# A change to a kernel

A Trainium2 kernel in Tile. Each change is traced through the code before it is run; then its result is given, and at the end why.

## The inputs

From the reference program:

~~~python
D_MODEL = 2048
BATCH = 1
SEQ = 512
DEPTH = 1
CHUNK = 64
MIX_WIDTH = D_MODEL
POOL_WIDTH = MIX_WIDTH // 2
POOL_WINDOWS = (2, 4, 8, 16)
POOL_GROUP = POOL_WIDTH // len(POOL_WINDOWS)
HGRN_WIDTH = MIX_WIDTH - POOL_WIDTH
HGRN_HEAD_DIM = 128
HGRN_HEADS = HGRN_WIDTH // HGRN_HEAD_DIM
IN_WIDTH = POOL_WIDTH + 4 * HGRN_WIDTH
D_FF = 4 * D_MODEL
EPS = 1e-6
kernel_name = "hybrid_pool_hgrn2_sandwich_block"
_drawn_inputs = setup_inputs
def setup_inputs(seed: int = 0) -> dict:
    key = jax.random.key(seed)
    ks = jax.random.split(key, 16)
    f32 = jnp.float32
    nrm = lambda k, s, sc: jax.random.normal(k, s, f32) * sc
    gain = lambda k, s: 1.0 + 0.05 * jax.random.normal(k, s, f32)
    return {
        "x": jax.random.normal(ks[0], (BATCH, SEQ, D_MODEL), f32),
        "w_in": nrm(ks[1], (DEPTH, D_MODEL, IN_WIDTH), D_MODEL ** -0.5),
        "pool_w": nrm(ks[2], (DEPTH, len(POOL_WINDOWS), POOL_GROUP, POOL_GROUP), POOL_GROUP ** -0.5),
        "pool_b": nrm(ks[3], (DEPTH, len(POOL_WINDOWS), POOL_GROUP), 0.02),
        "pool_scale": gain(ks[4], (DEPTH, POOL_WIDTH)),
        "lb_logits": nrm(ks[5], (DEPTH + 1, HGRN_WIDTH), 0.5),
        "hgrn_norm_w": gain(ks[6], (DEPTH, HGRN_WIDTH)),
        "w_out": nrm(ks[7], (DEPTH, MIX_WIDTH, D_MODEL), MIX_WIDTH ** -0.5),
        "norm_mix_pre": gain(ks[8], (DEPTH, D_MODEL)),
        "norm_mix_post": gain(ks[9], (DEPTH, D_MODEL)),
        "norm_mlp_pre": gain(ks[10], (DEPTH, D_MODEL)),
        "norm_mlp_post": gain(ks[11], (DEPTH, D_MODEL)),
        "w_mlp_in": nrm(ks[12], (DEPTH, D_MODEL, D_FF), D_MODEL ** -0.5),
        "w_mlp_out": nrm(ks[13], (DEPTH, D_FF, D_MODEL), D_FF ** -0.5),
    }
def setup_inputs(seed=0):
    import zlib
    import numpy as np
    out = dict(_drawn_inputs(seed))
    spreads = {}
    factors = {'pool_b': 5.34}
    for name, (base, spread) in spreads.items():
        noise = np.random.default_rng([zlib.crc32(name.encode()), seed]).standard_normal(out[name].shape)
        drawn = base * np.exp(spread * noise) if base else spread * noise
        out[name] = __import__('jax').numpy.asarray(drawn.astype(out[name].dtype))
    for name, factor in factors.items():
        out[name] = (out[name] * factor).astype(out[name].dtype)
    return out
~~~

## The kernel

This version passes the check below. Parts that the changes do not touch are left out, as marked.

~~~python
from contextlib import ExitStack
import concourse.bass as bass
import concourse.tile as tile
from concourse import mybir
from concourse.masks import make_identity
from concourse._compat import with_exitstack
F32 = mybir.dt.float32
F32R = mybir.dt.float32r
U32 = mybir.dt.uint32
AF = mybir.ActivationFunctionType
ALU = mybir.AluOpType
AX = mybir.AxisListType
PSUM = bass.MemoryType.PSUM
P = 128
T = 512
NT = T // P
D = 2048
DFF = 8192
HW = 1024
EPS = 1e-6
PAD = 16
LEVELS = (1, 2, 4, 8, 16, 32, 64)
# ... lines 23 to 41 left out
):
# ... lines 43 to 50 left out
    const = ctx.enter_context(tc.tile_pool(name="const", bufs=1))
    small = ctx.enter_context(tc.tile_pool(name="small", bufs=2))
    pairs = ctx.enter_context(tc.tile_pool(name="pairs", bufs=6))
    wraw = ctx.enter_context(tc.tile_pool(name="wraw", bufs=2))
    wspl = ctx.enter_context(tc.tile_pool(name="wspl", bufs=2))
    dram = ctx.enter_context(tc.tile_pool(name="dram", bufs=1, space=bass.MemoryType.DRAM))
    psg_pool = tc.tile_pool(name="psg", bufs=4, space=PSUM)
    psg = psg_pool.__enter__()
    pss_pool = tc.tile_pool(name="pss", bufs=4, space=PSUM)
    pss = pss_pool.__enter__()
    x2_dram = dram.tile([T, D], F32, name="x2_dram")
    h1_dram = dram.tile([DFF // 512, 2, P, 4, 256], F32, name="h1_dram")
    ident = const.tile([P, P], F32, name="ident")
    make_identity(nc, ident)
    ones = const.tile([P, P], F32, name="ones")
    nc.gpsimd.memset(ones, 1.0)
    ones_r = const.tile([P, P], F32R, name="ones_r")
    nc.vector.tensor_copy(ones_r, ones)
    masks = {}
    for m in LEVELS[:-2]:
        nb = 64 // m
        mk = const.tile([P, nb, m], F32, name=f"mask{m}")
# ... lines 73 to 79 left out
    for w in (2, 4, 8, 16):
        e = const.tile([P, w], F32, name=f"edge{w}")
# ... lines 82 to 84 left out
    NV = 56
    vrows = const.tile([NV, P], F32, name="vrows")
    prow = const.tile([16, P], F32, name="prow")
    nc.sync.dma_start(prow, norm_mix_pre[0].rearrange("(r c) -> r c", c=P))
    eps_t = const.tile([P, 1], F32, name="eps_t")
    nc.vector.memset(eps_t, EPS)
    warm = const.tile([P, 1], F32, name="warm")
# ... lines 92 to 102 left out
    vec = const.tile([P, NV], F32, name="vec")
    def vcol(nm, i):
        return vec[:, voff[nm] + i:voff[nm] + i + 1]
    def vcols(nm, n):
        return vec[:, voff[nm]:voff[nm] + n]
    def rsqrt_tiny(dst, m_ap, n):
        s = small.tile([P, n], F32, name="rs_s")
        nc.scalar.activation(out=s, in_=m_ap, func=AF.Sqrt)
        nc.vector.reciprocal(out=dst, in_=s)
        t = small.tile([P, n], F32, name="rs_t")
        nc.vector.tensor_tensor(out=t, in0=dst, in1=dst, op=ALU.mult)
        nc.vector.tensor_tensor(out=t, in0=t, in1=m_ap, op=ALU.mult)
        nc.vector.tensor_scalar(out=t, in0=t, scalar1=-0.5, scalar2=1.5, op0=ALU.mult, op1=ALU.add)
        nc.vector.tensor_tensor(out=dst, in0=dst, in1=t, op=ALU.mult)
    def mean_eps(dst, ss, n):
        nc.vector.tensor_scalar(out=dst, in0=ss, scalar1=1.0 / n, scalar2=EPS, op0=ALU.mult, op1=ALU.add)
    def row_bcast(dst, col):
        dg = small.tile([P, NT, P], F32, tag="junk", name="rb_dg")
        nc.vector.tensor_tensor(out=dg, in0=ident.unsqueeze(1).to_broadcast([P, NT, P]),
                                in1=col.unsqueeze(2).to_broadcast([P, NT, P]), op=ALU.mult)
        yield 2
        ps = pss.tile([P, T], F32, tag="s", name="rb_ps")
        nc.tensor.matmul(ps, ones, dg.rearrange("p a b -> p (a b)"), start=True, stop=True)
        nc.scalar.copy(out=dst, in_=ps)
    class Clock:
        def __init__(self):
            self.tasks = []
        def add(self, gen, wait=0):
            self.tasks.append([wait, gen])
        def tick(self):
            for tk in list(self.tasks):
                if tk[0] > 0:
                    tk[0] -= 1
                if tk[0] == 0:
                    try:
                        tk[0] = next(tk[1])
                    except StopIteration:
                        self.tasks.remove(tk)
        def drain(self):
            while self.tasks:
                self.tick()
    clock = Clock()
    wlist = []
    wtiles = {}
    wnext = {"dma": 0, "split": 0}
    behind = {"dma": [], "split": []}
    def w_dma(pieces=1):
        g = w_dma_gen(pieces)
        if pieces > 1:
            return g
        next(g, None)
    def w_dma_gen(pieces):
# ... lines 155 to 161 left out
        raw = wraw.tile([P, 4, 512], F32, tag="raw", name=f"wr{i}")
# ... lines 163 to 168 left out
    def w_split_gen(pieces):
# ... lines 170 to 176 left out
        hi = wspl.tile([P, 4, 512], F32R, tag="hi", name=f"wh{i}")
        lo = wspl.tile([P, 4, 512], F32R, tag="lo", name=f"wl{i}")
# ... lines 179 to 187 left out
    def w_split(pieces=2):
        for _ in w_split_gen(pieces):
            pass
    def new_pair(nm):
        t = pairs.tile([P, 2, 4, 512], F32R, tag="pp", name=nm)
        return t[:, 0], t[:, 1]
    unit_no = [0]
    late = {}
    def take_unit():
        i = unit_no[0]
        unit_no[0] += 1
        while wnext["split"] <= i:
            w_split()
            w_dma()
        return wtiles.pop(i)
    def block(bank, act, w, j, w_stationary, first, last, kts=range(4)):
        (ah, al), (wh, wl) = act, w
        js = slice(j * P, (j + 1) * P)
        for kt in kts:
# ... lines 207 to 215 left out
    def new_banks(name):
        return [psg.tile([P, 512], F32, tag="g", name=f"{name}_{j}") for j in range(4)]
    def gemm_group(name, acts, w_stationary, evac, feeder=None, merge=0, during=None):
        banks = None
        n = len(acts)
        for ui in range(n - merge):
            act = acts[ui]
            if banks is None:
                banks = new_banks(name)
            if feeder and ui == 0:
# ... lines 226 to 229 left out
                for kt in range(4):
# ... lines 231 to 238 left out
                    for j in range(4):
                        block(banks[j], act, w, j, w_stationary, True, n == 1, kts=(kt,))
                    clock.tick()
                    if kt == 2:
                        next(sp, None)
# ... lines 244 to 250 left out
            for j in range(4):
                block(banks[j], act, w, j, w_stationary, ui == 0, ui == n - 1)
                if ui == n - 1:
                    evac(j, banks[j])
                if feeder and ui < n - 1:
                    feeder(ui + 1, j)
                if j < 2:
                    next(sp, None)
                    if j == 1:
                        w_dma()
                clock.tick()
        if merge:
            ws = []
# ... lines 264 to 270 left out
            for j in range(4):
                for k in range(merge):
                    ui = n - merge + k
                    block(banks[j], acts[ui], ws[k], j, w_stationary, ui == 0, ui == n - 1)
                    if ui == n - 1:
                        evac(j, banks[j])
                    clock.tick()
                    if during:
                        during(j, k)
# ... lines 280 to 288 left out
    NC = DFF // 512
    xT = [new_pair(f"xT{u}") for u in range(4)]
    ss_x = const.tile([P, NT, 4], F32, name="ss_x")
    rstd1 = const.tile([P, NT], F32, name="rstd1")
    rbc = const.tile([P, T], F32, name="rbc")
    hg = tc.tile_pool(name="hg", bufs=1)
    hgp = hg.__enter__()
    xts = []
    for u in range(4):
        xt = hgp.tile([P, NT, 512], F32, tag=("Q", "K", "V", "ST")[u], name=f"xt{u}")
# ... lines 299 to 309 left out
    def keep_warm(n):
        ps = pss.tile([P, P], F32, tag="s", name="warm_ps")
        for _ in range(n):
            nc.tensor.matmul(ps, ident, ones, start=True, stop=True)
    keep_warm(6)
    npre = const.tile([P, 16], F32, name="npre")
    pps = pss.tile([P, 512], F32, tag="s", name="pps")
    nc.tensor.transpose(out=pps[:, :16], in_=prow, identity=ident[:16, :16])
    nc.vector.tensor_copy(npre, pps[:, :16])
    def vec_task():
        vps = pss.tile([P, 512], F32, tag="s", name="vps")
        nc.tensor.transpose(out=vps[:, :NV], in_=vrows, identity=ident[:NV, :NV])
        nc.vector.tensor_copy(vec, vps[:, :NV])
        yield 1
    def feed(pair, kt, srcs, gain):
        ph, pl = pair
        ps = pss.tile([P, 512], F32, tag="s", name="fps")
        for t in range(NT):
            nc.tensor.transpose(out=ps[:, t * P:(t + 1) * P], in_=srcs[t], identity=ident)
        nc.scalar.activation(out=ph[:, kt, :], in_=ps, func=AF.Copy, scale=gain)
        nc.vector.scalar_tensor_tensor(out=pl[:, kt, :], in0=ps, scalar=gain, in1=ph[:, kt, :].bitcast(F32),
                                       op0=ALU.mult, op1=ALU.subtract)
    def feed_x(u, kt):
        feed(xT[u], kt, [xts[u][:, t, kt * P:(kt + 1) * P] for t in range(NT)], npre[:, u * 4 + kt:u * 4 + kt + 1])
    def norm1_task():
        for u in range(4):
            for t in range(NT):
                junk = small.tile([P, 512], F32, tag="junk", name="junk")
                nc.scalar.activation(out=junk, in_=xts[u][:, t, :], func=AF.Square,
                                     accum_out=ss_x[:, t, u:u + 1])
            yield 1
        ssr = small.tile([P, NT], F32, name="ssr")
        nc.vector.tensor_reduce(out=ssr, in_=ss_x, axis=AX.X, op=ALU.add)
        mean_eps(ssr, ssr, D)
        rsqrt_tiny(rstd1, ssr, NT)
        yield from row_bcast(rbc, rstd1)
    lbv = const.tile([P, 8], F32, name="lbv")
    nomlb = const.tile([P, 8], F32, name="nomlb")
    omlb = const.tile([P, 8], F32, name="omlb")
    def lower_bound_task():
        mx = small.tile([P, 8], F32, name="lb_mx")
        e0 = small.tile([P, 8], F32, name="lb_e0")
        e1 = small.tile([P, 8], F32, name="lb_e1")
# ... lines 353 to 364 left out
    def pool_chunk(c, tags):
        st = {}
        UW = PAD + T
        def evac(j, bank):
            if j == 0:
                st["U"] = hgp.tile([P, 4, UW], F32, tag=tags[0], name=f"pu{c}")
                nc.gpsimd.memset(st["U"][:, :, 0:PAD], 0.0)
                st["pw"] = hgp.tile([P, 2, 2, 256], F32, tag="ST", name=f"pw{c}")
                nc.sync.dma_start(st["pw"], pool_w[0, 2 * c:2 * c + 2].rearrange("g (ct p) o -> p g ct o", p=P))
            nc.vector.tensor_tensor(out=st["U"][:, j, PAD:], in0=bank, in1=rbc, op=ALU.mult)
        def task():
            U = st["U"]
            A = hgp.tile([P, 4, UW], F32, tag=tags[1], name=f"pa{c}")
            B = hgp.tile([P, 4, UW], F32, tag=tags[2], name=f"pb{c}")
            def add(dst, src, sh, lo, sl):
                nc.vector.tensor_tensor(out=dst[:, sl, lo:], in0=src[:, sl, lo:], in1=src[:, sl, lo - sh:UW - sh],
                                        op=ALU.add)
            def diff(g, w, s):
                sl = slice(2 * g, 2 * g + 2)
                nc.vector.tensor_tensor(out=s[:, sl, PAD:PAD + w], in0=s[:, sl, PAD:PAD + w],
                                        in1=edge[w].unsqueeze(1).to_broadcast([P, 2, w]), op=ALU.mult)
                nc.vector.scalar_tensor_tensor(out=s[:, sl, PAD:], in0=s[:, sl, PAD:], scalar=1.0 / w,
                                               in1=U[:, sl, PAD:], op0=ALU.mult, op1=ALU.subtract)
            lo2, hi2 = slice(0, 2), slice(2, 4)
            pw = hgp.tile([P, 2, 2, 2, 256], F32R, tag="K", name=f"ps{c}")
# ... lines 390 to 392 left out
            def split(g, sl, s):
                nc.scalar.copy(out=dh[:, sl], in_=s[:, sl, PAD:])
                nc.vector.tensor_tensor(out=dl[:, sl], in0=s[:, sl, PAD:], in1=dh[:, sl].bitcast(F32), op=ALU.subtract)
# ... lines 396 to 419 left out
            for g, (w, s) in enumerate(ws):
                for o in range(2):
                    ps = pss.tile([P, 512], F32, tag="s", name="pps")
# ... lines 423 to 436 left out
    class Hgrn:
        def __init__(self, c):
            self.c = c
        def evac_f(self, j, bank):
            if j == 0:
                self.F = hgp.tile([P, 4, T], F32, tag="F", name=f"F{self.c}")
            nc.vector.tensor_tensor(out=self.F[:, j, :], in0=bank, in1=rbc, op=ALU.mult)
        def gates(self):
            self.K = hgp.tile([P, 4, T], F32, tag="K", name=f"K{self.c}")
# ... lines 446 to 456 left out
        def evac_q(self, j, bank):
            if j == 0:
                self.Q = hgp.tile([P, 4, T], F32, tag="Q", name=f"Q{self.c}")
            nc.vector.tensor_tensor(out=self.Q[:, j, :], in0=bank, in1=rbc, op=ALU.mult)
            if j == 0:
                clock.add(chain(self.scores, self.states), 0)
        def evac_v(self, t, bank):
            if t == 0:
                self.V = hgp.tile([P, NT, 512], F32, tag="V", name=f"V{self.c}")
            nc.scalar.activation(out=self.V[:, t, :], in_=bank, func=AF.Copy, scale=rstd1[:, t:t + 1])
        def evac_g(self, t, bank):
            if t == 0:
                self.G = hgp.tile([P, NT, 512], F32, tag="K", name=f"G{self.c}")
            nc.scalar.activation(out=self.G[:, t, :], in_=bank, func=AF.Sigmoid, scale=rstd1[:, t:t + 1])
        def scores(self):
            F, Q, K = self.F, self.Q, self.K
            self.ST = hgp.tile([P, 4, NT, P], F32, tag="ST", name=f"ST{self.c}")
            sc = hgp.tile([P, 2, 2, 512], F32R, tag="V", name=f"sc{self.c}")
            def col_products(i, a, b):
                pr = small.tile([P, 512], F32, tag="junk", name="pr")
                nc.vector.tensor_tensor(out=pr.rearrange("p (h x) -> p h x", h=a.shape[1]), in0=a, in1=b, op=ALU.mult)
                nc.scalar.copy(out=sc[:, i, 0], in_=pr)
                nc.vector.tensor_tensor(out=sc[:, i, 1], in0=pr, in1=sc[:, i, 0].bitcast(F32), op=ALU.subtract)
            def col_sums(i):
                ps = pss.tile([P, 512], F32, tag="s", name="cps")
                nc.tensor.matmul(ps, ones_r, sc[:, i, 0], start=True, stop=False)
                nc.tensor.matmul(ps, ones_r, sc[:, i, 1], start=False, stop=True)
                return ps
            def diag(h):
                nc.vector.tensor_tensor(out=self.ST[:, h], in0=col_sums(h % 2).rearrange("p (w t) -> p w t", t=P),
                                        in1=ident.unsqueeze(1).to_broadcast([P, NT, P]), op=ALU.mult)
            def halves(x, hp, k):
                return x[:, 2 * hp:2 * hp + 2].rearrange("p h (b two) -> p h b two", two=2)[:, :, :, k]
# ... lines 490 to 503 left out
        def level(self, m, hp):
            nb = 64 // m
            hs = slice(2 * hp, 2 * hp + 2)
            Q, K = self.Q[:, hs], self.K[:, hs]
            ps = pss.tile([P, 2, NT, nb, m], F32, tag="s", name="lps")
# ... lines 509 to 518 left out
        def decay(self, m, hp):
            hs = slice(2 * hp, 2 * hp + 2)
            NB = 2 * T // (2 * m)
            Qv, Kv, Fv = (x[:, hs].rearrange("p h (b two i) -> p (h b) two i", two=2, i=m)
                          for x in (self.Q, self.K, self.F))
            nc.vector.tensor_tensor(out=Qv[:, :, 1, :], in0=Qv[:, :, 1, :],
                                    in1=Fv[:, :, 0, m - 1:m].to_broadcast([P, NB, m]), op=ALU.mult)
            nc.vector.tensor_tensor(out=Kv[:, :, 0, :], in0=Kv[:, :, 0, :],
                                    in1=Fv[:, :, 1, m - 1:m].to_broadcast([P, NB, m]), op=ALU.mult)
            nc.vector.tensor_tensor(out=Fv[:, :, 1, m - 1:m], in0=Fv[:, :, 1, m - 1:m],
                                    in1=Fv[:, :, 0, m - 1:m], op=ALU.mult)
        def merge(self, m, hp, ps):
            nb = 64 // m
            dst = self.ST[:, 2 * hp:2 * hp + 2].rearrange("p h w (b two i) -> p (h w) b two i", two=2, i=m)
            src = ps.rearrange("p (x b i) -> p x b i", b=nb, i=m)
            if m >= 32:
                for b in range(nb):
                    r = slice(2 * m * b, 2 * m * b + m)
                    nc.scalar.copy(out=dst[r, :, b, 1, :], in_=src[r, :, b, :])
            else:
                mk = masks[m].bitcast(U32).unsqueeze(1).to_broadcast([P, 8, nb, m])
                nc.vector.copy_predicated(dst[:, :, :, 1, :], mk, src)
        def states(self):
            self.S = []
            kts = {}
            for h in range(5):
                if h < 4:
                    tp = pss.tile([P, NT, P], F32, tag="s", name="ktps")
                    for w in range(3):
                        nc.tensor.transpose(out=tp[:, w, :], in_=self.K[:, h, w * P:(w + 1) * P], identity=ident)
                    kts[h] = hgp.tile([P, 3, P], F32, tag="KT", bufs=2, name="kt")
                    nc.scalar.copy(out=kts[h], in_=tp[:, 0:3, :])
                if h:
                    g = h - 1
                    kv = pss.tile([P, NT, P], F32, tag="s", name="kvps")
# ... lines 554 to 556 left out
                    S = hgp.tile([P, 3, P], F32, tag=f"S{g}", name=f"S{self.c}_{g}")
                    nc.vector.tensor_copy(S[:, 0, :], kv[:, 0, :])
                    for w in (1, 2):
                        nc.vector.scalar_tensor_tensor(out=S[:, w, :], in0=S[:, w - 1, :],
                                                       scalar=self.F[:, g, w * P + 127:w * P + 128],
                                                       in1=kv[:, w, :], op0=ALU.mult, op1=ALU.add)
                    self.S.append(S)
                yield 1
        def outputs(self):
            c = self.c
            ssh = small.tile([P, 4, NT], F32, name="ssh")
            for h in range(4):
                hs = slice(h * P, (h + 1) * P)
                po = pss.tile([P, NT, P], F32, tag="s", name="po")
                for w in range(NT):
                    nc.tensor.matmul(po[:, w, :], self.ST[:, h, w, :], self.V[:, w, hs], start=True, stop=w == 0)
                    if w:
                        nc.tensor.matmul(po[:, w, :], self.Q[:, h, w * P:(w + 1) * P], self.S[h][:, w - 1, :],
                                         start=False, stop=True)
                nc.vector.tensor_tensor(out=self.G[:, :, hs], in0=po, in1=self.G[:, :, hs], op=ALU.mult)
                sq = small.tile([P, 512], F32, tag="junk", name="junk")
                nc.scalar.activation(out=sq.rearrange("p (w e) -> p w e", e=P), in_=self.G[:, :, hs], func=AF.Square)
                nc.vector.tensor_reduce(out=ssh[:, h, :], in_=sq.rearrange("p (w e) -> p w e", e=P),
                                        axis=AX.X, op=ALU.add)
                yield 1
            rh = small.tile([P, 4, NT], F32, name="rh")
            sf = ssh.rearrange("p a b -> p (a b)")
            mean_eps(sf, sf, P)
            rsqrt_tiny(rh.rearrange("p a b -> p (a b)"), sf, 16)
            ph, pl = new_pair(f"mh{c}")
            mixp[("h", c)] = (ph, pl)
            for h in range(4):
                Gv = self.G[:, :, h * P:(h + 1) * P]
                nc.vector.tensor_tensor(out=Gv, in0=Gv, in1=rh[:, h, :].unsqueeze(2).to_broadcast([P, NT, P]),
                                        op=ALU.mult)
            yield 2
            for h in range(4):
                ps = pss.tile([P, 512], F32, tag="s", name="ops")
                for w in range(NT):
                    nc.tensor.transpose(out=ps[:, w * P:(w + 1) * P], in_=self.G[:, w, h * P:(h + 1) * P],
                                        identity=ident)
                g = vcol("hnw", 4 * c + h)
                nc.scalar.activation(out=ph[:, h, :], in_=ps, func=AF.Copy, scale=g)
                nc.vector.scalar_tensor_tensor(out=pl[:, h, :], in0=ps, scalar=g, in1=ph[:, h, :].bitcast(F32),
                                               op0=ALU.mult, op1=ALU.subtract)
                yield 1
    hgr = [Hgrn(0), Hgrn(1)]
    pe0, pt0 = pool_chunk(0, ("F", "Q", "V"))
    pe1, pt1 = pool_chunk(1, ("F", "Q", "V"))
    evacs = {U0: pe0, U1: pe1}
    for c in range(2):
        evacs[(F0, F1)[c]] = hgr[c].evac_f
        evacs[(Q0, Q1)[c]] = hgr[c].evac_q
        evacs[(V0, V1)[c]] = hgr[c].evac_v
        evacs[(G0, G1)[c]] = hgr[c].evac_g
    def chain(*gens):
        for g in gens:
            yield from g()
    clock.add(norm1_task(), 3)
    clock.add(vec_task(), 9)
    clock.add(lower_bound_task(), 14)
    for ci, c in enumerate(proj_order):
        gemm_group(f"pj{c}", xT, c not in (V0, V1, G0, G1), evacs[c],
                   feeder=feed_x if ci == 0 else None)
        if c == U0:
            clock.add(pt0(), 1)
        elif c == U1:
            clock.add(pt1(), 1)
        elif c in (F0, F1):
            clock.add(hgr[c == F1].gates(), 1)
        elif c in (G0, G1):
            clock.add(hgr[c == G1].outputs(), 1)
    class MixActs:
        order = (("h", 0), ("p", 0), ("h", 1), ("p", 1))
        def __len__(self):
            return 4
        def __getitem__(self, i):
            return mixp[self.order[i]]
    ss_m = const.tile([P, NT, 4], F32, name="ss_m")
    def late_pools():
        clock.drain()
        hg.__exit__(None, None, None)
        yp = ctx.enter_context(tc.tile_pool(name="yp", bufs=2))
        tp2 = ctx.enter_context(tc.tile_pool(name="tp2", bufs=3))
        late["tp2"], late["yp"] = tp2, yp
        ys = [yp.tile([P, 2, D], F32, tag="Y", name=f"Y{k}") for k in range(2)]
        late["Y"] = [ys[t // 2][:, t % 2, :] for t in range(NT)]
        late["wpost"] = tp2.tile([P, D], F32, tag="big", bufs=1, name="wpost")
        nc.gpsimd.dma_start(late["wpost"], norm_mix_post[0:1, :].broadcast_to([P, D]))
        nc.scalar.mul(late["wpost"], late["wpost"], -0.5)
    def row_rstd(t):
        ss = small.tile([P, 1], F32, name="sst")
        m = small.tile([P, 1], F32, name="msq")
        y = small.tile([P, 1], F32, name="rt_y")
        r = small.tile([P, 1], F32, name="rt")
        nc.vector.tensor_reduce(out=ss, in_=ss_m[:, t, :], axis=AX.X, op=ALU.add)
        nc.scalar.activation(out=y, in_=ss, func=AF.Sqrt, scale=1.0 / D, bias=eps_t)
        mean_eps(m, ss, D)
        nc.vector.reciprocal(out=y, in_=y)
        nc.vector.scalar_tensor_tensor(out=r, in0=y, scalar=m, in1=y, op0=ALU.mult, op1=ALU.mult)
        nc.vector.scalar_tensor_tensor(out=r, in0=r, scalar=3.0, in1=y, op0=ALU.subtract, op1=ALU.mult)
        return r
    ss2 = const.tile([P, NT, 4], F32, name="ss2")
    rstd2 = const.tile([P, NT], F32, name="rstd2")
    def residual_task(t):
        Y = late["Y"]
        rt = row_rstd(t)
        for u in range(4):
            us = slice(u * 512, (u + 1) * 512)
            yv = Y[t][:, us]
            nc.vector.scalar_tensor_tensor(out=yv, in0=yv, scalar=rt, in1=late["xr", t][:, us],
                                           op0=ALU.mult, op1=ALU.add)
            if t >= 2 and u == 1:
                yield 2
        nc.gpsimd.dma_start((out2d if t < 3 else x2_dram)[t * P:(t + 1) * P, :], Y[t])
        if t < 2:
            yield 3
            row_square(t)
    def row_square(t):
        for u in range(4):
            junk = small.tile([P, 512], F32, tag="junk", name="junk")
            nc.scalar.activation(out=junk, in_=late["Y"][t][:, u * 512:(u + 1) * 512], func=AF.Square,
                                 accum_out=ss2[:, t, u:u + 1])
    def norm2_task():
        for t in (2, 3):
            row_square(t)
            yield 1
        ssr = small.tile([P, NT], F32, name="ssr")
        nc.vector.tensor_reduce(out=ssr, in_=ss2, axis=AX.X, op=ALU.add)
        mean_eps(ssr, ssr, D)
        rsqrt_tiny(rstd2, ssr, NT)
        yield from row_bcast(rbc, rstd2)
        late["rbc2"] = True
    def load_xr(i):
        xr = pairs.tile([P, 2, D], F32, tag="pp", name=f"xr{i}")
        for k in range(2):
            t = 2 * i + k
            nc.gpsimd.dma_start(xr[:, k], x2d[t * P:(t + 1) * P, :])
            late["xr", t] = xr[:, k]
    def evac_mix(n):
        def f(t, bank):
            if n == 0 and t == 0:
                late_pools()
            yv = late["Y"][t][:, n * 512:(n + 1) * 512]
            junk = small.tile([P, 512], F32, tag="junk", name="junk")
            nc.scalar.activation(out=junk, in_=bank, func=AF.Square, accum_out=ss_m[:, t, n:n + 1])
            nc.vector.tensor_tensor(out=yv, in0=bank, in1=late["wpost"][:, n * 512:(n + 1) * 512], op=ALU.mult)
            if n == 3:
                clock.add(residual_task(t), 0)
        return f
    NP = DFF // 1024
    ORDER = (1, 2, 5, 3, 6, 7, 4)
    slots = [(g, i, q) for g in range(2 * NP) for i in ORDER for q in range(2)]
    X, YZ, HI, LO, A = {}, {}, {}, {}, {}
    def w_block(g, a, b, q):
        if g < NP:
            w, r0, c0 = w1, (2 * (a - 1) + q) * 512, (2 * g + b - 1) * 512
        else:
            w, r0, c0 = w2, (2 * (g - NP) + a - 1) * 512, (2 * q + b - 1) * 512
        return w[r0:r0 + 512, c0:c0 + 512].rearrange("(kt p) c -> p kt c", p=P)
    def load_x(x):
        if x < 4 * NP:
            nc.sync.dma_start(X[x % 3], w_block(x // 2, 1, 1, x % 2))
    def load_yz(n):
        if n < 8 * NP:
            g, k = divmod(n, 4)
            nc.sync.dma_start(YZ[n % 2], w_block(g, 2, 1 + k // 2, k % 2))
    def split_gen(k):
        if k >= len(slots):
            return
        g, i, q = slots[k]
        x, n = 2 * g + q, 4 * g + q + (0 if i == 2 else 2)
        raw, hi, lo = X[x % 3] if i in (1, 5, 6, 4) else YZ[n % 2], HI[k % 2], LO[k % 2]
        for h in range(2):
            ks = slice(2 * h, 2 * h + 2)
            nc.scalar.copy(out=hi[:, ks, :], in_=raw[:, ks, :])
            nc.vector.tensor_tensor(out=lo[:, ks, :], in0=raw[:, ks, :], in1=hi[:, ks, :].bitcast(F32),
                                    op=ALU.subtract)
            if h == 0:
                yield
        more = {1: (1, 2), 5: (2, 2), 6: (2, 1), 3: (1, 2)}.get(i)
        if more:
            nc.gpsimd.dma_start(raw, w_block(g, *more, q), accum_op=ALU.add)
        elif i == 4:
            load_x(x + 3)
        else:
            load_yz(n + 2)
    def w_split_all(k):
        for _ in split_gen(k):
            pass
    def begin_x(x):
        X[x] = wraw.tile([P, 4, 512], F32, tag="raw", name=f"X{x}")
        load_x(x)
    def new_act(i, pool=None, tag="pp"):
        A[i] = (pool or pairs).tile([P, 2, 8, 256], F32R, tag=tag, name=f"a{i}")
    def split_in(i, q, src, neg=False):
        a = A[i][:, :, 4 * q:4 * q + 4]
        if neg:
            nc.scalar.activation(out=a[:, 0], in_=src, func=AF.Copy, scale=-1.0)
            nc.vector.scalar_tensor_tensor(out=a[:, 1], in0=src, scalar=-1.0, in1=a[:, 0].bitcast(F32),
                                           op0=ALU.mult, op1=ALU.subtract)
        else:
            nc.scalar.copy(out=a[:, 0], in_=src)
            nc.vector.tensor_tensor(out=a[:, 1], in0=src, in1=a[:, 0].bitcast(F32), op=ALU.subtract)
    def to_sum(dst, src, op):
        nc.vector.tensor_tensor(out=dst, in0=dst, in1=src, op=op)
    RM = {}
    def raw_in(tp, kh, q):
        if (tp, kh) == (2, 2):
            if q not in RM:
                RM[q] = tp2.tile([P, 4, 256], F32, tag="tmp", bufs=3, name=f"A22{q}")
            return RM[q]
        return RM[tp, kh][:, 4 * q:4 * q + 4]
    def feed_in(tp, u, engine):
        dst = raw_in(tp, 1 + u // 2, u % 2)
        for k2 in range(2):
            ps = pss.tile([P, 2, 256], F32, tag="s", name="fps")
            for k in range(2):
                c = u * 512 + (2 * k2 + k) * P
                for t in range(2):
                    nc.tensor.transpose(out=ps[:, k, t * P:(t + 1) * P],
                                        in_=late["Y"][2 * tp - 2 + t][:, c:c + P], identity=ident)
            g0 = u * 4 + 2 * k2
            if engine == "act":
                for k in range(2):
                    nc.scalar.activation(out=dst[:, 2 * k2 + k], in_=ps[:, k], func=AF.Copy,
                                         scale=vcol("mpre", g0 + k))
            else:
                gain = vec[:, voff["mpre"] + g0:voff["mpre"] + g0 + 2].unsqueeze(2).to_broadcast([P, 2, 256])
                nc.vector.tensor_tensor(out=dst[:, 2 * k2:2 * k2 + 2], in0=ps, in1=gain, op=ALU.mult)
    def during_mix(j, k):
        if (j, k) == (2, 1):
            for x in range(2):
                if x not in X:
                    begin_x(x)
            yx = pairs.tile([P, 2, 2048], F32, tag="pp", name="YX")
            X[2], YZ[1] = (yx[:, h].rearrange("p (a b) -> p a b", a=4) for h in range(2))
            ru = pairs.tile([P, 2, 8, 256], F32, tag="pp", name="RU")
            RM[1, 1] = yx[:, 0].rearrange("p (a b) -> p a b", a=8)
            RM[2, 1], RM[1, 2] = ru[:, 0], ru[:, 1]
            load_yz(1)
            new_act(1)
            feed_in(1, 0, "act")
            split_in(1, 0, raw_in(1, 1, 0))
        elif (j, k) == (3, 0):
            HI[0] = wspl.tile([P, 4, 512], F32R, tag="hi", name="mh0")
            LO[0] = wspl.tile([P, 4, 512], F32R, tag="lo", name="ml0")
            w_split_all(0)
    behind["dma"] = [lambda: begin_x(0), lambda: begin_x(1)]
    for n in range(4):
        if n == 2:
            load_xr(0)
            load_xr(1)
        last = n == 3
        gemm_group(f"om{n}", MixActs(), False, evac_mix(n), merge=2 if last else 0,
                   during=during_mix if last else None)
    tp2, yp = late["tp2"], late["yp"]
    YZ[0] = tp2.tile([P, 4, 512], F32, tag="big", bufs=1, name="YZ0")
    load_yz(0)
    HI[1] = wspl.tile([P, 4, 512], F32R, tag="hi", name="mh1")
    LO[1] = wspl.tile([P, 4, 512], F32R, tag="lo", name="ml1")
    ps_in = [psg.tile([P, 512], F32, tag="g", name=f"mi{k}") for k in range(4)]
    PA, PG = ps_in[0:2], ps_in[2:4]
    def spl(i, q, tp, kh, neg=False):
        return lambda: split_in(i, q, raw_in(tp, kh, q), neg)
    def acc(dst, src, op, q):
        return lambda: to_sum(raw_in(*dst, q), raw_in(*src, q), op)
    def s7(q):
        return acc((1, 1), (2, 1), ALU.subtract, q)
    def s1(q):
        return acc((2, 1), (2, 2), ALU.subtract, q)
    def s2(q):
        return acc((2, 2), (1, 1), ALU.add, q)
    def s3(q):
        return acc((1, 2), (2, 2), ALU.subtract, q)
    def feed_step(tp, u, engine):
        return lambda: feed_in(tp, u, engine)
    plan = {
        0: ([feed_step(1, 1, "act"), spl(1, 1, 1, 1)], [feed_step(1, 2, "dve")]),
        1: ([lambda: new_act(2), spl(2, 0, 1, 2)], [feed_step(1, 3, "act")]),
        2: ([spl(2, 1, 1, 2), feed_step(2, 0, "dve")], [feed_step(2, 2, "act"), s7(0)]),
        3: ([lambda: new_act(5), s1(0), spl(5, 0, 2, 1), feed_step(2, 1, "dve")], [feed_step(2, 3, "act"), s7(1), lambda: clock.add(norm2_task(), 0)]),
        4: ([s1(1), spl(5, 1, 2, 1), lambda: new_act(4), spl(4, 0, 2, 2)], [s2(0), s3(0)]),
        5: ([lambda: new_act(6, yp, "Y"), spl(6, 0, 2, 2, True), lambda: new_act(3, yp, "Y"), spl(3, 0, 1, 2)],
            [spl(4, 1, 2, 2), s2(1), s3(1)]),
        6: ([spl(3, 1, 1, 2)], [spl(6, 1, 2, 2, True)]),
        8: ([lambda: new_act(7), spl(7, 0, 1, 1)], []),
        9: ([spl(7, 1, 1, 1)], []),
        10: ([lambda: load_x(2)], []),
    }
    def products_in(k, hook):
        g, i, q = slots[k]
        main = PA if i in (1, 6, 7, 4) else PG
        a, hi, lo = A[i], HI[k % 2], LO[k % 2]
        first = i in (1, 2, 5) and q == 0
        mk = [(m, kt) for m in range(4) for kt in range(4)]
        if k == 0:
            mk.sort(key=lambda x: x[1])
        for n, (m, kt) in enumerate(mk):
            r = a[:, :, 4 * q + kt]
            ms = slice(m * P, (m + 1) * P)
            st, sp = first and kt == 0, q == 1 and kt == 3
            if g:
                o = main[m // 2][:, m % 2].rearrange("p (a b) -> p a b", a=2)
                nc.tensor.matmul(o, hi[:, kt, ms], r, start=st, stop=False, skip_group_check=True)
                nc.tensor.matmul(o[:, 0], lo[:, kt, ms], r[:, 0], start=False, stop=sp, skip_group_check=True)
            else:
                o = main[m // 2][:, (m % 2) * 256:(m % 2) * 256 + 256]
                for oi, (l, x) in enumerate(((hi, 0), (hi, 1), (lo, 0))):
                    nc.tensor.matmul(o, l[:, kt, ms], r[:, x], start=st and oi == 0 and m % 2 == 0,
                                     stop=sp and oi == 2, skip_group_check=True)
            if n % 4 == 3:
                hook(n // 4)
    tmp = {}
    def new_tmp(i):
        tmp[i] = tp2.tile([P, 4, 256], F32, tag="tmp", bufs=3, name=f"t{i}")
    def finish_in(i, tp, c):
        t = tmp[i]
        rb = rbc[:, (tp - 1) * 256:tp * 256].unsqueeze(1).to_broadcast([P, 4, 256])
        nc.vector.scalar_tensor_tensor(out=t, in0=t, scalar=0.0, in1=rb, op0=ALU.max, op1=ALU.mult)
        yield
        nc.scalar.activation(out=t, in_=t, func=AF.Square)
        nc.gpsimd.dma_start(h1_dram[c, tp - 1], t)
    def run_ends():
        for e in list(ends):
            if next(e, "end") == "end":
                ends.remove(e)
    def evac_in(k, h):
        g, i, q = slots[k]
        if q == 0:
            return
        def half(banks, s_):
            if s_ is None:
                return banks[h].rearrange("p (a b) -> p a b", a=2)
            return banks[h][:, :, s_ * 256:(s_ + 1) * 256]
        def add(j, banks, sign=ALU.add, parts=(0, 1)):
            t = tmp[j][:, 2 * h:2 * h + 2]
            for s_ in (parts if g else (None,)):
                nc.vector.tensor_tensor(out=t, in0=t, in1=half(banks, s_), op=sign)
        def take(j, banks):
            nc.scalar.copy(out=tmp[j][:, 2 * h:2 * h + 2], in_=half(banks, 0 if g else None))
            if g:
                add(j, banks, parts=(1,))
        if h == 0 and i in (1, 5, 6, 4):
            new_tmp(i)
        if i == 1:
            take(1, PA)
        elif i == 2:
            add(1, PG)
        elif i == 5:
            take(5, PG)
        elif i == 6:
            take(6, PA)
            t = tmp[6][:, 2 * h:2 * h + 2]
            nc.vector.tensor_tensor(out=t, in0=half(PG, 0 if g else None), in1=t, op=ALU.subtract)
            if g:
                add(6, PG, parts=(1,))
        elif i == 7:
            add(5, PA, ALU.subtract)
        elif i == 4:
            take(4, PA)
        if h == 1:
            if i == 2:
                ends.append(finish_in(1, 1, 2 * g))
            elif i == 6:
                ends.append(finish_in(6, 1, 2 * g + 1))
            elif i == 7:
                ends.append(finish_in(5, 2, 2 * g + 1))
            elif i == 4:
                ends.append(finish_in(4, 2, 2 * g))
    ends = []
    M = {}
    n_in = 14 * NP
    last_in = n_in - 14
    def begin_out(d):
        if d == 1:
            M["r"] = pairs.tile([P, 2, 2, 4, 256], F32, tag="pp", name="r")
            load_r(0)
        elif d == 3:
            M["12"] = pairs.tile([P, 2, 2, 4, 256], F32R, tag="pp", name="o12")
            AO[1], AO[2] = M["12"][:, 0], M["12"][:, 1]
        elif d == 5:
            t = pairs.tile([P, 2, 2, 4, 256], F32R, tag="pp", name="o53")
            AO[5], AO[3] = t[:, 0], t[:, 1]
        elif d == 7:
            M["y1"] = yp.tile([P, 2, D], F32, tag="Y", name="YT1")
        elif d == 9:
            M["y2"] = yp.tile([P, 2, D], F32, tag="Y", name="YT2")
        elif d == 11:
            t = pairs.tile([P, 2, 2, 4, 256], F32R, tag="pp", name="o67")
            AO[6], AO[7] = t[:, 0], t[:, 1]
        elif d == 13:
            t = pairs.tile([P, 2, 2, 4, 256], F32R, tag="pp", name="o4")
            AO[4] = t[:, 0]
    AO = {}
    def load_r(p):
        if p < NP:
            for h in range(2):
                nc.sync.dma_start(M["r"][:, h].rearrange("p a j t -> p a (j t)"),
                                  h1_dram[2 * p + h].rearrange("a p j t -> p a (j t)"))
    def r_block(tp, kh):
        return M["r"][:, kh - 1, tp - 1]
    def split_a(i, src):
        a = AO[i]
        nc.scalar.copy(out=a[:, 0], in_=src)
        nc.vector.tensor_tensor(out=a[:, 1], in0=src, in1=a[:, 0].bitcast(F32), op=ALU.subtract)
    SO = {}
    def sum_a(dst, a, b, op):
        if dst not in SO:
            SO[dst] = tp2.tile([P, 4, 256], F32, tag="tmp", bufs=3, name=f"S{dst}")
        nc.vector.tensor_tensor(out=SO[dst], in0=a if a is not None else SO[1 - dst],
                                in1=b if b is not None else SO[1 - dst], op=op)
    def act_steps(p):
        return [
            (1, 2, lambda: split_a(1, r_block(1, 1))),
            (2, 4, lambda: split_a(2, r_block(1, 2))),
            (0, 0, lambda: sum_a(0, r_block(2, 1), r_block(2, 2), ALU.subtract)),
            (5, 6, lambda: split_a(5, SO[0])),
            (0, 0 if p else 14, lambda: sum_a(1, None, r_block(1, 1), ALU.subtract)),
            (0, 0, lambda: sum_a(0, r_block(1, 2), None, ALU.add)),
            (3, 8, lambda: split_a(3, SO[0])),
            (6, 10, lambda: split_a(6, SO[1])),
            (0, 0, lambda: sum_a(1, r_block(1, 1), r_block(2, 1), ALU.subtract)),
            (7, 12, lambda: split_a(7, SO[1])),
            (4, 14, lambda: (split_a(4, r_block(2, 2)), load_r(p + 1))),
        ]
    pend = []
    for p in range(NP):
        for n, (i, free, f) in enumerate(act_steps(p)):
            pend.append((p, i, f, n_in + 14 * p + max(free - 14, -8 + n)))
    ready = set()
    def run_pend(k, most=2):
        for _ in range(most):
            if pend and pend[0][3] <= k:
                p, i, f, _at = pend.pop(0)
                f()
                if i:
                    ready.add((p, i))
    for k in range(n_in):
        g = slots[k][0]
        before, amid = plan.get(k, ([], []))
        def hook(n):
            if n == 0:
                if "rbc2" in late:
                    run_ends()
            if n == 1:
                for f in amid:
                    f()
                evac_in(k, 0)
        w_split_all(k + 1)
        for f in before:
            f()
        products_in(k, hook)
        evac_in(k, 1)
        run_pend(k, 1)
        clock.tick()
        if k >= last_in:
            begin_out(k - last_in)
        if k == 13:
            assert "rbc2" in late
            pss_pool.__exit__(None, None, None)
            psg_pool.__exit__(None, None, None)
            psm_pool = tc.tile_pool(name="psm", bufs=1, space=PSUM, reuse_waits="tile")
            psm = psm_pool.__enter__()
            ps_in = [psm.tile([P, 2, 512], F32, name=f"ps{q}") for q in range(4)]
            PA, PG = ps_in[2:4], ps_in[0:2]
    run_ends()
    run_ends()
    psm_pool.__exit__(None, None, None)
    pso = ctx.enter_context(tc.tile_pool(name="pso", bufs=1, space=PSUM, reuse_waits="tile"))
    al = [pso.tile([P, 2, 512], F32, name="al0")] + [[pso.tile([P, 512], F32, name=f"al1{h}") for h in range(2)]]
    ga = [pso.tile([P, 2, 512], F32, name=f"ga{q}") for q in range(2)]
    def products(k):
        g, i, q = slots[k]
        bank = (al if i in (1, 6, 7, 4) else ga)[q]
        a, hi, lo = AO[i], HI[k % 2], LO[k % 2]
        hk = [(h, kt) for kt in range(4) for h in range(2)]
        if k == len(slots) - 1:
            hk.sort()
        for h, kt in hk:
            ts = slice(h * P, (h + 1) * P)
            for oi, (l, r) in enumerate(((0, hi), (0, lo), (1, hi))):
                nc.tensor.matmul(bank[h] if type(bank) is list else bank[:, h, :], a[:, l, kt, ts], r[:, kt, :],
                                 start=i in (1, 2, 5) and kt == 0 and oi == 0,
                                 stop=kt == 3 and oi == 2, skip_group_check=True)
    TARGET = {1: (1, 1, 1), 2: (1, 1, 1), 5: (2, 2, 1), 3: (1, 2, 1), 6: (1, 2, -1), 7: (2, 2, -1), 4: (2, 1, 1)}
    FIRST, LAST = (1, 5, 3, 4), (2, 6, 7, 4)
    def y_rows(t):
        return M["y1" if t < 2 else "y2"][:, t % 2]
    def evac_out(k):
        g, i, q = slots[k]
        bank = (al if i in (1, 6, 7, 4) else ga)[q]
        tp, b, sign = TARGET[i]
        n = 2 * q + b - 1
        cs = slice(n * 512, (n + 1) * 512)
        yv = M["y1" if tp == 1 else "y2"][:, :, cs]
        final = g == 2 * NP - 1 and i in LAST
        end = k == len(slots) - 1
        op = ALU.add if sign > 0 else ALU.subtract
        for hs in [slice(h, h + 1) for h in range(2)] if type(bank) is list else [slice(0, 2)]:
            src = bank[hs.start].unsqueeze(1) if type(bank) is list else bank
            if g == NP and i in FIRST:
                nc.scalar.copy(out=yv[:, hs], in_=src)
                continue
            nc.vector.tensor_tensor(out=yv[:, hs], in0=yv[:, hs], in1=src, op=op)
            if not final:
                continue
            def rest(hs=hs):
                for h in range(hs.start, hs.stop):
                    t = 2 * tp - 2 + h
                    junk = small.tile([P, 512], F32, tag="junk", name="junk")
                    nc.scalar.activation(out=junk, in_=yv[:, h], func=AF.Square, accum_out=ss_m[:, t, n:n + 1])
                yw = M["yw", n][:, hs] if ("yw", n) in M and tp == 2 else yv[:, hs]
                wp = M["wpost"][:, cs].unsqueeze(1).to_broadcast([P, hs.stop - hs.start, 512])
                nc.vector.tensor_tensor(out=yw, in0=yv[:, hs], in1=wp, op=ALU.mult)
            if end:
                rest()
                for f in finish_steps(2 + hs.start):
                    f()
            else:
                later.append(rest)
    later = []
    def finish_steps(t):
        rt = []
        y = y_rows(t)
        rows = slice(t * P, (t + 1) * P)
        def part(c0, c1, engine):
            src = M["yw", c0 // 512][:, t % 2] if t >= 2 and c1 - c0 == 512 and ("yw", c0 // 512) in M else y[:, c0:c1]
            if engine == "act":
                nc.scalar.activation(out=y[:, c0:c1], in_=src, func=AF.Copy, scale=rt[0])
            elif t == 2:
                nc.vector.tensor_scalar(out=y[:, c0:c1], in0=src, scalar1=rt[0], scalar2=None, op0=ALU.mult)
            else:
                nc.vector.scalar_tensor_tensor(out=y[:, c0:c1], in0=src, scalar=rt[0], in1=M["xs"][:, c0:c1],
                                               op0=ALU.mult, op1=ALU.add)
        def store(c0, c1):
            if t < 3:
                nc.gpsimd.dma_start(out2d[rows, c0:c1], y[:, c0:c1], accum_op=ALU.add)
            else:
                nc.sync.dma_start(out2d[rows, c0:c1], y[:, c0:c1])
        def step(*parts):
            def f():
                if not rt:
                    rt.append(row_rstd(t))
                for c0, c1, engine in parts:
                    part(c0, c1, engine)
                store(parts[0][0], parts[-1][1])
            return f
        if t < 2:
            return [step((0, 1024, "act")), step((1024, 2048, "act"))]
        if t == 2:
            return [step((0, 512, "act"), (512, 1024, "act")), step((1024, 1536, "dve"), (1536, 2048, "dve"))]
        return [step((0, 512, "dve"), (512, 1024, "dve")), step((1024, 1536, "dve")), step((1536, 2048, "dve"))]
    def load_xs(t, tl):
        M["xs"] = tl
        nc.sync.dma_start(tl, x2_dram[t * P:(t + 1) * P, :])
    def flat(tl):
        return tl.rearrange("p a b c -> p (a b c)")
    base = len(slots) - 14
    steps = []
    for k in range(n_in, len(slots)):
        g, i, q = slots[k]
        assert (g - NP, i) in ready
        products(k)
        w_split_all(k + 1)
        for f in later:
            f()
        later.clear()
        run_pend(k)
        d = k - base
        if d == -1:
# ... lines 1128 to 1131 left out
        elif d == 4:
            assert not pend
            load_xs(3, flat(M["r"][:, 0]))
            for n in (0, 2):
                M["yw", n] = tp2.tile([P, 2, 512], F32, tag="tmp", bufs=3, name=f"yw{n}")
# ... lines 1137 to 1143 left out
_INS = ['x', 'w_in', 'pool_w', 'pool_b', 'pool_scale', 'lb_logits', 'hgrn_norm_w', 'w_out',
        'norm_mix_pre', 'norm_mix_post', 'norm_mlp_pre', 'norm_mlp_post', 'w_mlp_in', 'w_mlp_out']
def kernel(**inputs):
# ... lines 1147 to 1151 left out
    for name in _INS:
        a = np.ascontiguousarray(inputs[name])
        arrays[f"in_{name}"] = a
        args.append(nc.dram_tensor(f"in_{name}", a.shape, mybir.dt.from_np(a.dtype), kind="ExternalInput").ap())
    args.append(nc.dram_tensor("out_0", (1, T, D), F32, kind="ExternalOutput").ap())
# ... lines 1157 to 1161 left out
~~~

## The check

Each version is built for the chip and then run in the instruction-level simulator with its race detector on. The run must end, and the outputs must be finite and agree with the reference within bounds. A version can fail by a data race, a semaphore race, a deadlock, NaN or inf, wrong values, a read of memory that it has not written, or a refusal by the build. The simulator fills memory that was never written with NaN and refuses most reads of bytes that still belong to an earlier tile. Tile gives a tile its slot at its first write; tiles of one tag take their slots in the order in which the code first writes them, while other ready work may be reordered; a deadlock over slots is found when the kernel is built. The race detector takes semaphore waits and drains, with what follows from them, as order. Queue order serves between TensorE's matmuls and transposes, except in the row-tile case below; on another engine it does not order a compute instruction's write after an earlier compute instruction's read, whatever the distance. It also counts as data races, when nothing orders them, two engines on one PSUM bank and 32-partition quadrant, reads included; two matmuls from different row tiles of one tiling mode into one bank and quadrant; and two Pool instructions in which different Q7 cores both read or both write the same 16 partitions, the cores being counted from each operand's start partition. A wait on an engine's compute instruction covers its earlier compute instructions. Most reads of SBUF or PSUM bytes last written under another tensor's name are refused, padding included.

## Change 1, to the kernel above

~~~diff
--- before.py
+++ after.py
@@ -669,7 +669,7 @@
             if t >= 2 and u == 1:
                 yield 2
         nc.gpsimd.dma_start((out2d if t < 3 else x2_dram)[t * P:(t + 1) * P, :], Y[t])
-        if t < 2:
+        if t < 1:
             yield 3
             row_square(t)
     def row_square(t):
@@ -678,7 +678,7 @@
             nc.scalar.activation(out=junk, in_=late["Y"][t][:, u * 512:(u + 1) * 512], func=AF.Square,
                                  accum_out=ss2[:, t, u:u + 1])
     def norm2_task():
-        for t in (2, 3):
+        for t in (1, 2, 3):
             row_square(t)
             yield 1
         ssr = small.tile([P, NT], F32, name="ssr")
@@ -834,8 +834,9 @@
     plan = {
         0: ([feed_step(1, 1, "act"), spl(1, 1, 1, 1)], [feed_step(1, 2, "dve")]),
         1: ([lambda: new_act(2), spl(2, 0, 1, 2)], [feed_step(1, 3, "act")]),
-        2: ([spl(2, 1, 1, 2), feed_step(2, 0, "dve")], [feed_step(2, 2, "act"), s7(0)]),
-        3: ([lambda: new_act(5), s1(0), spl(5, 0, 2, 1), feed_step(2, 1, "dve")], [feed_step(2, 3, "act"), s7(1), lambda: clock.add(norm2_task(), 0)]),
+        2: ([spl(2, 1, 1, 2), feed_step(2, 0, "dve")],
+            [feed_step(2, 2, "act"), s7(0), lambda: clock.add(norm2_task(), 0)]),
+        3: ([lambda: new_act(5), s1(0), spl(5, 0, 2, 1), feed_step(2, 1, "dve")], [feed_step(2, 3, "act"), s7(1)]),
         4: ([s1(1), spl(5, 1, 2, 1), lambda: new_act(4), spl(4, 0, 2, 2)], [s2(0), s3(0)]),
         5: ([lambda: new_act(6, yp, "Y"), spl(6, 0, 2, 2, True), lambda: new_act(3, yp, "Y"), spl(3, 0, 1, 2)],
             [spl(4, 1, 2, 2), s2(1), s3(1)]),
@@ -1000,16 +1001,16 @@
                 if "rbc2" in late:
                     run_ends()
             if n == 1:
+                evac_in(k, 0)
                 for f in amid:
                     f()
-                evac_in(k, 0)
         w_split_all(k + 1)
         for f in before:
             f()
+        clock.tick()
         products_in(k, hook)
         evac_in(k, 1)
         run_pend(k, 1)
-        clock.tick()
         if k >= last_in:
             begin_out(k - last_in)
         if k == 13:
~~~

### Trace

1. The diff, in order.
 - `residual_task`: `t < 2` becomes `t < 1`, so row 1 no longer squares itself.
 - `norm2_task`: rows (1, 2, 3), one extra step. It touches `ss2`, tag "junk" and `late["Y"]`.
 - `plan`: the `clock.add(norm2_task(), 0)` moves from amid k=3 to amid k=2.
 - `hook`: `evac_in(k, 0)` now precedes the `amid` functions. It touches PSUM `PA`/`PG` and tag "tmp".
 - Main loop: `clock.tick()` moves from after `evac_in(k, 1)` to before `products_in`, after the `before` functions.

2. Residual timing. The last mix group ticks at (j,k) = (0,0) to (3,1).
 - Residual 0 runs at (0,1) and yields 3. It resumes at (2,0) with `row_square(0)`.
 - Residual 1 runs at (1,1) and ends there.
 - Residual 2 starts at (2,1), yields 2, and finishes at (3,1).
 - Residual 3 starts at (3,1) and yields 2 after u=1.
 The new ticks in k=0 and k=1 count it 2, 1, 0, so u=2 and u=3 are written inside k=1. Outside `residual_task`, the first reader of those columns of `Y[3]` is `feed_step(2, 2, "act")`, amid k=2. The order holds.

3. Is every column of `ss2` written? Row 0 is written at (2,0). `norm2_task` is added amid k=2, after that iteration's tick. So k=3 squares row 1, k=4 row 2, and k=5 row 3. The reduce is in k=6. All 16 columns are written before it.

4. Does `rbc` come in time? Step k=6 makes `rstd2` and `dg`, then `yield 2` counts down. Tick k=8 runs the matmul and copy, then sets `late["rbc2"]`. That tick precedes `products_in(8)`, whose hook n=0 first calls `run_ends()`. Before, the flag was set at the end of k=7, with the same first consumer. The assertion at k=13 holds, and the "s" tile is used before `pss_pool.__exit__`.

5. Are the Y slots still held when the late rows are read? `yp` has two "Y" slots: Y0 (rows 0, 1) and Y1 (rows 2, 3). The k=5 `before` list has `new_act(6, yp, "Y")`, `spl(6, 0, ...)`, `new_act(3, yp, "Y")`, `spl(3, 0, 1, 2)`. A[6] can take Y0, whose last read is `row_square(1)` in k=3. A[3] needs Y1. The k=5 tick comes after this list, so `row_square(3)` reads Y1 later in the code than A[3]'s first write. Formerly that read came at the end of k=4.

6. Does that make a cycle? A[3]'s first write waits for Y1's release, which waits for all its accessors, `row_square(3)` among them. What does `row_square(3)` need? It needs `Y[3]` (complete in k=1), a "junk" slot and its `ss2` columns. The preceding "junk" tiles are those of `row_square(2)` in k=4, read by nothing else, and no function in k=5's `before` list takes that tag. It reads neither A[3] nor anything computed from it; A[3]'s products start at k=6. The square is therefore ready work, and it can be placed on ScalarE before the blocked copy. The order of first writes within "Y" (A[6], then A[3]) is kept. Because the slot is handed over only after the release, the square cannot read A[3]'s bytes.

7. Could another blocked tile stand in between? Tag "tmp" has three slots: t1 (k=1), A220 (k=2), A221 (k=3). t5 is first written in `evac_in(5, 0)`, now ahead of `spl(4,1)`, `s2(1)` and `s3(1)`. It needs A220, whose users are `s1(0)`, `spl(4,0)`, `s2(0)`, `s3(0)` and `spl(6,0)`, all earlier. The three moved functions use q=1, thus A221. t6 at k=9 takes A221, last read by `spl(6, 1)` amid k=6. None of these feeds `row_square(3)`.

8. Does the swap in `hook` read an unfinished bank? At n=1, blocks m=0 and m=1 are issued, which fill bank index 0 for q=1. `evac_in(k, 0)` reads only `banks[0]`; later matmuls use index 1. At k=1 t1 still precedes A220. Bank dependencies are tracked by Tile.

9. New operands: none. `row_square(1)` is the same ScalarE activation on SBUF, and Y0 is unmodified after the residual, since the subtractions of `s7` and the rest act on `RM` tiles. The left-out tail of `gemm_group` does not alter the printed tick order in the main loop.

10. Weighing. The riskiest access is the k=5 `row_square(3)` read of Y1, standing after `spl(3, 0, 1, 2)`. It is closed by its operands `late["Y"][t]`, `junk` and `ss2`, none of which depends on A[3], so the release can be reached. If the scheduler failed to advance it, the build would report a deadlock, which is the remaining risk. The forecast is a pass.

Verdict before the run: it passes the check (chance of passing: 66 in 100).

### Result

The version deadlocked.

~~~text
DeadlockException: Deadlock detected!
Tile a3_5120 (needed by I-5121, InstTensorCopy from kernel.py::759) is waiting for a slot of tag 'Y' of pool 'yp' (bufs=2); all of that tag's slots are held by Y1_3826, a6_5117.
If the tiles on a line above must be live at the same time, raise bufs= for their tag or give some of them another tag.
  line 1158, in kernel: with tile.TileContext(nc) as tc:
~~~

## Trying a fix

Step 5 named the inversion, and step 10 its risk: a3_5120, wanted by I-5121, finds tag 'Y' held by Y1_3826 and a6_5117. Step 6's advance of `row_square(3)` did not happen. The repair must trace that read before A[3]'s first write; moving the tick keeps the change's schedule.

~~~diff
--- before.py
+++ after.py
@@ -1006,7 +1006,7 @@
                     f()
         w_split_all(k + 1)
+        clock.tick()
         for f in before:
             f()
-        clock.tick()
         products_in(k, hook)
         evac_in(k, 1)
~~~

The k=5 tick now issues `row_square(3)` before `new_act(6, yp, "Y")` and `new_act(3, yp, "Y")`, so Y1's last access precedes both claims. Ticks still precede `products_in`; the reduce stays in k=6 and `rbc` in k=8. Residual 3 still finishes in k=1, before `feed_step(2, 2, "act")`. A hidden "tmp" fault from the swapped `evac_in` remains possible, but t5 needs only A220, whose uses are earlier. A pass is likely. Chance of passing: 88 in 100.

The patched version passed the check.

The run confirms that tracing `row_square(3)` ahead of the k=5 `before` list removes the deadlock; the patched version was not run on a chip. It does not show how the scheduler held the square back. The patch cures the fault for the check. It gives up the tick's place after the `before` functions. Moving A[3]'s allocation and first split into k=5's amid list is another place, untested.

## Why change 1 failed

The deciding rule is that the old tile's last use must be scheduled before the write with which a new tile takes its slot. It comes from the message and the repair together. Y1's release waits for all its accessors, and the late square was likely stuck behind A[3]'s blocked copy, both being ScalarE work. Before the change, the tick at the end of k=4 issued that square ahead of both claims.

On a chip. The build stops while the instructions are being ordered, so no program exists and nothing reaches a chip.

The trace in hindsight. Step 6 went wrong. It dismissed the inversion that step 5 had found with "The square is therefore ready work, and it can be placed on ScalarE before the blocked copy". It checked data dependencies and the "junk" slot, and assumed that the scheduler would let a later instruction pass a slot-blocked one on the same engine. In this kernel, under `tc.manual_schedule()`, it does not.

The printed code showed `bufs=2`, two "Y" allocations in one `before` list, and both the blocked copy and the square on ScalarE. Step 10 repeated the error by calling the read closed, though it named the right risk and the right failure. Of the deciding steps, the recounts in 2, 3, 4 and 7 hold. The patched version keeps their iteration numbers and changes the place of the tick within an iteration.

To carry over. When a task's tick is moved, recount the iteration of its last use of each pooled tile, and its place within that iteration, and compare it with the first write of the tile that takes the slot. If that use is now traced after that write, on the same engine under `tc.manual_schedule()` and with all slots held, do not count on reordering to save it.
